# A change to a kernel

A Trainium2 kernel in Tile. Each change is traced through the code before it is run; then its result is given, and at the end why.

## The inputs

From the reference program:

~~~python
D_MODEL = 1024
BATCH = 1
SEQ = 256
DEPTH = 2
N_MIXERS = 2
N_ATTN_LAYERS = (DEPTH + 1) // 2
N_SSM_LAYERS = DEPTH // 2
D_FF = 2816
ATTN_HEADS = 16
ATTN_HEAD_DIM = 64
KV_RANK = 256
IDX_HEADS = 8
IDX_HEAD_DIM = 64
TOPK_MAX = 256
Q_BLOCK = 128
ATTN_Q_DIM = ATTN_HEADS * ATTN_HEAD_DIM
ATTN_IN = ATTN_Q_DIM + KV_RANK + IDX_HEADS * IDX_HEAD_DIM + IDX_HEAD_DIM + IDX_HEADS
SSM_INNER = 2 * D_MODEL
SSM_HEAD_DIM = 64
SSM_HEADS = SSM_INNER // SSM_HEAD_DIM
SSM_GROUPS = 4
SSM_STATE = 128
SSM_CONV = 4
SSM_CHUNK = 128
SSM_CONV_DIM = SSM_INNER + 2 * SSM_GROUPS * SSM_STATE
SSM_IN = SSM_INNER + SSM_CONV_DIM + SSM_HEADS
DEEPNORM_ALPHA = (2.0 * DEPTH) ** 0.25
DEEPNORM_BETA = (8.0 * DEPTH) ** -0.25
LN_EPS = 1e-5
RMS_EPS = 1e-6
kernel_name = 'hybrid_dsa_ssd_macaron_deepnorm'
~~~

The reference program's inputs, by name, type and shape:

~~~text
x: float32 [1, 256, 1024]
ln_g: float32 [2, 3, 1024]
ln_b: float32 [2, 3, 1024]
ffn1_w_in: float32 [2, 1024, 5632]
ffn1_w_out: float32 [2, 2816, 1024]
ffn2_w_in: float32 [2, 1024, 5632]
ffn2_w_out: float32 [2, 2816, 1024]
attn_w_in: float32 [1, 1024, 1864]
attn_kv_norm: float32 [1, 256]
attn_w_uk: float32 [1, 16, 64, 256]
attn_w_uv: float32 [1, 16, 256, 64]
attn_w_out: float32 [1, 1024, 1024]
ssm_w_in: float32 [1, 1024, 5152]
ssm_conv_w: float32 [1, 4, 3072]
ssm_conv_b: float32 [1, 3072]
ssm_dt_bias: float32 [1, 32]
ssm_a_log: float32 [1, 32]
ssm_d: float32 [1, 32]
ssm_norm_g: float32 [1, 2048]
ssm_w_out: float32 [1, 2048, 1024]
~~~

## The kernel

This version passes the check below. Parts that the changes do not touch are left out, as marked.

~~~python
from contextlib import ExitStack
import numpy as np
import concourse.bass as bass
import concourse.tile as tile
from concourse import mybir
from concourse._compat import with_exitstack
from concourse.masks import make_identity
F32 = mybir.dt.float32
F32R = mybir.dt.float32r
AF = mybir.ActivationFunctionType
ALU = mybir.AluOpType
AX = mybir.AxisListType
D = 1024
SEQ = 256
DEPTH = 2
DK = D // 128
FF = 2816
NJ = FF // 128
HEADS = 16
HD = 64
KVR = 256
IH = 8
TOPK = 64
INNER = 2048
SH = 32
SG = 4
ALPHA = (2.0 * DEPTH) ** 0.25
LN_EPS = 1e-5
RMS_EPS = 1e-6
MASKED = -1e30
TAKEN = -3e38
OQ, OC, OQI, OKI, OWI = 0, 1024, 1280, 1792, 1856
OZ, OXS, OB, OCC, ODT = 0, 2048, 4096, 4608, 5120
NA_ATTN = KVR + IH + HD
class Plan:
    def __init__(self):
        self.raws, self.forms = [], []
    def raw(self, a):
        self.raws.append(a)
        return len(self.raws) - 1
    def append(self, a):
        self.forms.append((self.raw(a), None, False))
        return self.forms[-1][0]
    def sum(self, r, other, dma=False):
        self.forms.append((r, other, dma))
WIDE = 2
LAG = 6
SEVEN = (8, 12, 16)
MOST = 2500
def ffn_steps():
    steps, j, o = [], 2 * WIDE, 0
    while j < NJ:
        kind, n = ('S', 4) if j in SEVEN else ('R', 1)
        j += n
        outs = list(range(o, min(o + 4, max(o, j - LAG))))
        o += len(outs)
        steps.append((kind, j - n, outs))
    assert o == NJ - LAG, o
    return steps
def ffn_units(ws, wi, wo, wide, lag, last=True):
    def colblk(c0):
        return wi[:, c0:c0 + 128]
    def ktile(blk):
        n = blk.shape[1]
        return blk.reshape(DK, 128, n).transpose(1, 0, 2)
    def out_unit(j):
        ws.append(wo[j * 128:(j + 1) * 128])
# ... lines 68 to 73 left out
    def quarter(j, kh):
        blk = np.concatenate([wi[:, j * 128:(j + 2) * 128], wi[:, FF + j * 128:FF + (j + 2) * 128]], axis=1)
        t = ktile(blk)
        return [t[:, k:k + 2].reshape(128, -1) for k in (4 * kh, 4 * kh + 2)]
# ... lines 78 to 80 left out
            def out():
                o = outs.pop(0)
                if o is not None:
                    out_unit(o)
# ... lines 85 to 107 left out
def a_units(ws, blk, per):
    t = blk.reshape(DK, 128, -1).transpose(1, 0, 2)
    for k in range(0, DK, per):
        n = min(per, DK - k)
        ws.append(t[:, k:k + n].reshape(128, -1))
def b_units(ws, wi, c0, n):
    for c in range(c0, c0 + n * 128, 128):
        ws.append(wi[:, c:c + 128].reshape(DK, 128, 128).transpose(1, 0, 2).reshape(128, -1))
# ... lines 116 to 129 left out
    def zcol(g):
        return wi[:, OZ + g * 512:OZ + (g + 1) * 512]
    def out(g, k0, k1):
        for k in range(4 * g + k0, 4 * g + k1):
            ws.append(wo[k * 128:(k + 1) * 128])
    def xs(g, i0, i1):
        b_units(ws, wi, OXS + g * 512 + i0 * 128, i1 - i0)
# ... lines 137 to 150 left out
WARM = 3
FILL = 2
def all_units(v):
    ws = Plan()
    ffn_units(ws, v['ffn1_w_in'][0], v['ffn1_w_out'][0], WIDE, LAG)
    attn_units(ws, v['attn_w_in'][0], v['attn_w_uk'][0], v['attn_w_uv'][0], v['attn_w_out'][0])
    ffn_units(ws, v['ffn2_w_in'][0], v['ffn2_w_out'][0], WIDE, LAG, False)
    ffn_units(ws, v['ffn1_w_in'][1], v['ffn1_w_out'][1], WIDE, LAG, False)
    ssd_units(ws, v['ssm_w_in'][0], v['ssm_w_out'][0])
    ffn_units(ws, v['ffn2_w_in'][1], v['ffn2_w_out'][1], WIDE, LAG, False)
    return ws
class Weights:
# ... lines 163 to 169 left out
        self.scale = {}
# ... lines 171 to 183 left out
    def parts(self, u):
        w = self.widths[self.forms[u][0]]
        return [(0, w // 2), (w // 2, w // 2)] if u == 0 else [(0, w)]
    def load(self):
        r = self.loaded
        w = self.widths[r]
        t = self.raw_tile("raw")
        for c, n in self.parts(0) if r == 0 else [(0, w)]:
            self.nc.sync.dma_start(t[:, c:c + n], bass.AP(tensor=self.src.tensor, offset=self.offs[r] + c,
                                                          ap=[[w, 128], [1, n]]))
        self.raw[r] = t
        self.loaded += 1
    def used(self, r):
        self.uses[r] -= 1
        if not self.uses[r]:
            self.raw.pop(r)
            self.dead += 1
    def owe(self, cols):
        self.debt += cols
    def product(self):
        self.debt = max(self.debt - 2400, 0)
    def add(self, u):
        r, other, _ = self.forms[u]
        self.nc.gpsimd.dma_start(self.raw[r], self.raw[other], accum_op=ALU.add)
        self.used(other)
        self.added.add(u)
        self.adds.remove(u)
    def early(self):
        for u in self.adds[:8]:
            r, other, _ = self.forms[u]
            form, use = self.prior[u]
            if max(r, other) < self.loaded and max(form, -1) < self.made and form not in self.late \
                    and (use is None or use < self.summed):
                self.add(u)
# ... lines 218 to 233 left out
    def sums(self, ahead=2):
        self.early()
        while self.summed < min(self.n, self.made + ahead):
            u = self.summed
            form = self.prior[u][0]
            if self.forms[u][1] is not None and u not in self.added and (form >= self.made or form in self.late):
                return
            self.sum()
        self.early()
    def make(self, between=None):
# ... lines 244 to 249 left out
        h = self.sp.tile([128, 1024], F32R, name=f"wh{u}", tag="wh", bufs=self.slots)
        lo = self.sp.tile([128, 1024], F32R, name=f"wl{u}", tag="wl", bufs=self.slots)
# ... lines 252 to 267 left out
    def lows(self, keep=0):
        while len(self.late) > max(keep, 0):
            u = self.late.pop(0)
            h, lo = self.hl[u]
            r = self.forms[u][0]
            raw = self.raw[r]
            for c, n in self.parts(u):
                s = slice(c, c + n)
                if u in self.scale:
                    self.nc.vector.scalar_tensor_tensor(lo[:, s], raw[:, s], self.scale[u], h[:, s].bitcast(F32),
                                                        op0=ALU.mult, op1=ALU.subtract)
                else:
                    self.nc.vector.tensor_sub(lo[:, s], raw[:, s], h[:, s].bitcast(F32))
            self.used(r)
        self.prefetch()
    def prefetch(self):
        while self.loaded < self.nraw and self.loaded < self.dead + self.raws:
            self.load()
    def highs(self, n=1):
        while n and self.made < self.n and self.made < self.done + self.slots:
            self.make()
            n -= 1
    def pump(self, n=1, now=False, most=None):
        now = now or not self.defer
        if not now:
            self.lows()
        while n and self.made < self.n and self.made < self.done + self.slots:
            if most is not None and self.debt > most and self.made > self.done + 5:
                break
            self.make()
            n -= 1
        if now:
            self.lows()
        else:
            self.sums()
    def get(self, u):
        while self.made <= u:
            assert self.made < self.done + self.slots, (u, self.done)
            self.make()
        if u in self.late:
            self.lows(len(self.late) - 1 - self.late.index(u))
        return self.hl[u]
    def retire(self, upto):
        for u in [u for u in self.hl if u < upto]:
            self.free(u)
    def free(self, u):
        self.hl.pop(u)
        self.done += 1
def head_banks(n, per, base=0):
    return [[base + b + p + 2 * i for i in range(per)] for b in range(0, n, 2 * per) for p in range(2)]
def bcast_rows(ap, off, n):
    return bass.AP(tensor=ap.tensor, offset=ap.offset + off, ap=[[0, 128], [1, n]])
@with_exitstack
def trunk_kernel(ctx: ExitStack, tc: tile.TileContext, widths, forms, x, ln_g, ln_b, wts, kvg, convp,
                 dt_bias, a_log, d_skip, norm_g, out):
    nc = tc.nc
    SLOTS, RAWS = 10, 4
    consts = ctx.enter_context(tc.tile_pool(name="consts", bufs=1))
    ring = ctx.enter_context(tc.tile_pool(name="ring", bufs=1))
    wk = ctx.enter_context(tc.tile_pool(name="wk", bufs=1))
    dram = ctx.enter_context(tc.tile_pool(name="dram", bufs=1, space=bass.MemoryType.DRAM))
    psum = ctx.enter_context(tc.tile_pool(name="psum", bufs=1, space=bass.MemoryType.PSUM))
    ctx.enter_context(tc.manual_schedule())
    cnt = [0]
    def nm(s):
        cnt[0] += 1
        return f"{s}_{cnt[0]}"
    def f4(s):
        return wk.tile([128, 1024], F32, name=nm(s), tag="f4", bufs=12)
    def f2(s):
        return wk.tile([128, 512], F32, name=nm(s), tag="f2", bufs=9)
    def f1(s):
        return wk.tile([128, 256], F32, name=nm(s), tag="f1", bufs=6)
    def r2(s):
        return wk.tile([128, 512], F32R, name=nm(s), tag="r2", bufs=10)
    def tiny(s, n=32):
        return wk.tile([128, n], F32, name=nm(s), tag=f"tiny{n}", bufs=14 if n == 32 else 4)
    def consts_w(s):
        return wk.tile([128, 64], F32, name=nm(s), tag="sp" + s, bufs=1)
    def pmm():
        return psum.tile([128, 512], F32, name=nm("pmm"), tag="pmm", bufs=2)
    spare = [0]
    def pspare(n):
        spare[0] = (spare[0] + 1) % (n + 2)
        if spare[0] < 2:
            return pmm()
        a, b = divmod(spare[0] - 2, 2)
        return psum.tile([128, 512], F32, name=nm("psp"), tag=f"acc{a}{b}", bufs=1)
    def ptr():
        return psum.tile([128, 512], F32, name=nm("ptr"), tag="ptr", bufs=2)
    W = Weights(nc, f4, ring, wts, widths, forms, SLOTS, RAWS)
    xs_ = [consts.tile([128, D], F32, name=f"x{t}") for t in range(2)]
    def load_x(eng, t, hf):
        c = slice(hf * 512, (hf + 1) * 512)
        eng.dma_start(xs_[t][:, c], x[0, t * 128:(t + 1) * 128, c])
# ... lines 363 to 370 left out
    half = consts.tile([128, 1], F32, name="half")
    nc.vector.memset(half, 0.5)
    nc.scalar.activation(half, half, AF.Silu)
    ident = consts.tile([128, 128], F32, name="ident")
    make_identity(nc, ident)
    warm = ptr()
    def warm_up(n):
        for i in range(n):
            nc.tensor.transpose(warm[:, (i % 4) * 128:(i % 4 + 1) * 128], ident, ident)
    warm_up(10)
    tri = consts.tile([128, 128], F32, name="tri")
# ... lines 382 to 384 left out
    after = consts.tile([128, 128], F32, name="after")
    nc.gpsimd.memset(after, 1.0)
    nc.gpsimd.affine_select(after, after, pattern=[[-1, 128]], compare_op=ALU.is_gt, fill=0.0,
                            base=0, channel_multiplier=1)
    cbias = consts.tile([128, 128], F32, name="cbias")
# ... lines 390 to 392 left out
    mhalf = consts.tile([128, 1], F32, name="mhalf")
    nc.gpsimd.memset(mhalf, -0.5)
    kvg_sb = consts.tile([128, 2], F32, name="kvg_sb")
    nc.gpsimd.dma_start(kvg_sb, kvg)
    convp_sb = consts.tile([128, 5, 24], F32, name="convp_sb")
    nc.gpsimd.dma_start(convp_sb, convp)
    dtb = consts.tile([128, SH], F32, name="dtb")
    nc.gpsimd.dma_start(dtb, bcast_rows(dt_bias, 0, SH))
    al = consts.tile([128, SH], F32, name="al")
    nc.gpsimd.dma_start(al, bcast_rows(a_log, 0, SH))
    ng_sb = consts.tile([128, 16], F32, name="ng_sb")
    nc.gpsimd.dma_start(ng_sb, norm_g)
    dsk = consts.tile([128, SH], F32, name="dsk")
    nc.gpsimd.dma_start(dsk, bcast_rows(d_skip, 0, SH))
    def rsqrt_pool(src, eps):
        n = src.shape[1]
        e = tiny("rse")
        nc.gpsimd.tensor_scalar(e[:, :n], src, float(eps), None, op0=ALU.add)
        o = tiny("rs")
        nc.gpsimd.tensor_tensor(o[:, :n], e[:, :n], mhalf.to_broadcast([128, n]) if n > 1 else mhalf, op=ALU.pow)
        return o[:, :n]
    def split_psum(H, L, ps):
        nc.scalar.copy(H, ps)
        nc.vector.tensor_sub(L, ps, H.bitcast(F32))
    def mm3(ps, lh, ll, rh, rl, first, last, on=False):
        nc.tensor.matmul(ps, lh, rh, start=first, stop=False, skip_group_check=on)
        nc.tensor.matmul(ps, lh, rl, start=False, stop=False, skip_group_check=on)
        nc.tensor.matmul(ps, ll, rh, start=False, stop=last, skip_group_check=on)
    class XT:
        def __init__(self, ff=False):
            self.ff, self.ps, self.forms = ff, {}, {}
            self.HL = wk.tile([128, DK, 2 * SEQ], F32R, name=nm("xT"), tag="xT", bufs=1)
            self.H, self.L = self.HL[:, :, :SEQ], self.HL[:, :, SEQ:]
        def fill(self, t, hfs=(0, 1)):
            for hf in hfs:
                if self.ff:
                    ps = self.ps[t, hf] = psum.tile([128, 512], F32, name=nm("pxT"), tag=f"acc{t}{hf}", bufs=1)
                else:
                    ps = ptr()
                for i in range(4):
                    k = 4 * hf + i
                    nc.tensor.transpose(ps[:, i * 128:(i + 1) * 128], xs_[t][:, k * 128:(k + 1) * 128], ident)
                sl = (slice(None), slice(4 * hf, 4 * hf + 4), slice(t * 128, (t + 1) * 128))
                split_psum(self.H[sl], self.L[sl], ps.rearrange("p (k t) -> p k t", k=4))
        def sums(self, i):
# ... lines 438 to 440 left out
            def high(name, o):
                self.forms[name] = [wk.tile([128, 512], F32R, name=nm("xf"), tag="f2", bufs=9) for _ in range(2)]
                nc.scalar.copy(self.forms[name][0], o)
            def low(name, o):
                nc.vector.tensor_sub(self.forms[name][1], o, self.forms[name][0].bitcast(F32))
# ... lines 446 to 466 left out
        def side(self, name):
            if name in self.forms:
                H, L = self.forms[name]
                return lambda k: (H[:, k * 128:(k + 1) * 128], L[:, k * 128:(k + 1) * 128])
            t, c = int(name[1]) - 1, int(name[2]) - 1
            sl = slice(t * 128, (t + 1) * 128)
            return lambda k: (self.H[:, 4 * c + k, sl], self.L[:, 4 * c + k, sl])
    def load_ln(i):
        g, b = f4("lng"), f4("lnb")
        nc.gpsimd.dma_start(g, bcast_rows(ln_g, i * D, D))
        nc.gpsimd.dma_start(b, bcast_rows(ln_b, i * D, D))
        return g, b
    def layernorm(t, acc, c, gb, store=False, rest=None, mid=None, pre=None):
        g, b = gb
        st = tiny("st")
        x_ = xs_[t]
        def add(c0, c1, a):
            nc.vector.scalar_tensor_tensor(x_[:, c0:c1], a, c / ALPHA, x_[:, c0:c1], op0=ALU.mult, op1=ALU.add)
# ... lines 485 to 494 left out
        mv = tiny("mv", 16)
# ... lines 496 to 499 left out
        hs = [slice(0, 512), slice(512, D)]
        def center(sl):
            nc.vector.scalar_tensor_tensor(x_[:, sl], x_[:, sl], mv[:, 0:1], g[:, sl],
                                           op0=ALU.subtract, op1=ALU.mult)
        def scale(sl):
            nc.vector.scalar_tensor_tensor(x_[:, sl], x_[:, sl], rstd, b[:, sl], op0=ALU.mult, op1=ALU.add)
            if store:
                nc.sync.dma_start(out[0, t * 128:(t + 1) * 128, sl], x_[:, sl])
# ... lines 508 to 516 left out
    def accs(only=None):
        return {t: [psum.tile([128, 512], F32, name=nm("acc"), tag=f"acc{t}{h}", bufs=1) for h in range(2)]
                for t in range(2) if only in (None, t)}
    def proj_a(ps, xT, t, u0, n, per, retire, k0=0, k1=DK):
        for k in range(k0, k1):
            H, L = W.get(u0 + k // per)
            c = (k % per) * n
            sl = slice(t * 128, (t + 1) * 128)
            mm3(ps, xT.H[:, k, sl], xT.L[:, k, sl], H[:, c:c + n], L[:, c:c + n], k == 0, k == DK - 1)
            if retire and (k % per == per - 1 or k == DK - 1):
                W.retire(u0 + k // per + 1)
    def proj_b(ps, xT, u, retire=True):
        H, L = W.get(u)
        for k in range(DK):
            c = slice(k * 128, (k + 1) * 128)
            mm3(ps, H[:, c], L[:, c], xT.H[:, k, :], xT.L[:, k, :], k == 0, k == DK - 1)
        if retire:
            W.retire(u + 1)
    def proj_w(ps, xT, u):
        H, L = W.get(u)
        for k in range(DK):
            nc.tensor.matmul(ps, H[:, k * 128:(k + 1) * 128], xT.HL[:, k, :], start=k == 0, stop=False)
        for k in range(DK):
            nc.tensor.matmul(ps[:, :SEQ], L[:, k * 128:(k + 1) * 128], xT.H[:, k, :], start=False, stop=k == DK - 1)
        W.retire(u + 1)
    def out_k(acc, t, lh, ll, u, first, last):
        H, L = W.get(u)
        for hf in range(2):
            c = slice(hf * 512, (hf + 1) * 512)
            mm3(acc[t][hf], lh, ll, H[:, c], L[:, c], first, last)
    def tail(acc, c, gb, ks, u, lhs, first, last, hook=None, early=0, ff=False):
# ... lines 548 to 554 left out
        for t in range(2):
            for s, (i, hf) in enumerate(order[t]):
# ... lines 557 to 561 left out
                H, L = W.get(u + i)
# ... lines 563 to 573 left out
            if t and last:
                rest = pmm()[:, :256]
                for q, ps in enumerate((acc[t][1][:, :256], rest)):
                    ws = slice(512 + q * 256, 768 + q * 256)
                    for i, k in enumerate(ks):
                        H, L = W.get(u + i)
# ... lines 580 to 587 left out
    def ffn(xT, u0, ln_i, first=False, last=False, ff=False):
# ... lines 589 to 596 left out
        def later(f, d=1):
            while len(queue) < d:
                queue.append([])
            queue[d - 1].append(f)
        def items():
            for f in queue.pop(0) if queue else []:
                f()
        def step(n=2):
            items()
            W.pump(n, most=MOST)
        def tr(t, w, h):
            pt = psum.tile([128, 512], F32, name=nm("pht"), tag=f"acc1{t}", bufs=1) if w < WIDE else ptr()
            for i in range(2):
                nc.tensor.transpose(pt[:, i * 128:(i + 1) * 128], h[:, i * 128:(i + 1) * 128], ident)
            v = pt[:, :256].rearrange("p (j t) -> p j t", j=2)
            sl = (slice(None), slice(None), slice(t * 128, (t + 1) * 128))
            H, L = [a[w].rearrange("p (j t) -> p j t", j=2)[sl] for a in (hH, hL)]
            nc.scalar.copy(H, v)
            return lambda: nc.vector.tensor_sub(L, v, H.bitcast(F32))
        def glu(t, w, c, sil=None):
            g, h = (c[:, :256], c[:, 256:]) if sil is None else (sil, f1("h"))
            nc.scalar.activation(g, c[:, :256], AF.Silu)
            def mul():
                nc.vector.tensor_mul(h, c[:, 256:], g)
                W.owe(800)
                later(lambda: later(tr(t, w, h)), 4 if w < WIDE and not first else 2)
            later(mul)
        def wide(t, w, ps, k0, k1):
            proj_a(ps, xT, t, u + 4 * w, 512, 2, t == 1, k0, k1)
# ... lines 626 to 677 left out
        def lhs(j, t):
            s = slice((j % 2) * 256 + t * 128, (j % 2) * 256 + (t + 1) * 128)
            return hH[j // 2][:, s], hL[j // 2][:, s]
        def out_pieces(jjs):
            nonlocal u
            for jj in jjs:
                if not acc:
                    acc.update(accs())
                for t in range(2):
                    out_k(acc, t, *lhs(jj, t), u, jj == 0, False)
                W.product()
                u += 1
                W.retire(u)
                step()
        def product(ps, name, first):
            nonlocal u
            side = xT.side(name)
            for k in range(4):
                H, L = W.get(u + k // 2)
                c = slice((k % 2) * 512, (k % 2 + 1) * 512)
                mm3(ps, *side(k), H[:, c], L[:, c], first and not k, k == 3, not first)
            u += 2
            W.product()
            W.retire(u)
        def one(j):
# ... lines 703 to 706 left out
            H, L = [a[j // 2][:, (j % 2) * 256:(j % 2 + 1) * 256] for a in (hH, hL)]
            g, h = f1("gate"), f1("h")
            def half(o):
                nonlocal u
                ps = bank()
                proj_w(ps, xT, u)
                W.product()
                u += 1
                nc.scalar.copy(o, ps[:, SEQ:])
                return lambda: nc.vector.tensor_add(o, ps[:, :SEQ], o)
            def mul():
                nc.vector.tensor_mul(h, h, g)
                W.owe(1400)
                later(lambda: nc.scalar.copy(H, h))
                later(lambda: nc.vector.tensor_sub(L, h, H.bitcast(F32)), 2)
# ... lines 722 to 727 left out
        def seven(j, outs):
            outs = outs + [None] * (4 - len(outs))
            def out():
                o = outs.pop(0)
                if o is not None:
                    out_pieces([o])
# ... lines 734 to 736 left out
            X, Y, Z = pmm(), pmm(), None
            c1, c2 = f4("c1"), f4("c2")
            p1, u2, u3, y5 = c1[:, :512], c1[:, 512:], c2[:, :512], c2[:, 512:]
            def c12():
                nc.vector.tensor_sub(u2, Y, u2)
                W.owe(600)
                later(lambda: glu(0, w + 1, u2))
            def c22():
                nc.vector.tensor_sub(y5, y5, u3)
                W.owe(600)
                later(lambda: glu(1, w + 1, y5))
            def c11():
                nc.vector.tensor_add(p1, Z, p1)
                W.owe(600)
                later(lambda: glu(0, w, p1))
            product(X, "A11", True)
            product(Y, "Q1", True)
            nc.scalar.copy(p1, X)
            nc.scalar.copy(y5, Y)
            step(4)
            out()
            product(Y, "Q4", False)
            step()
            product(X, "S2", False)
            nc.scalar.copy(u2, X)
            later(c12)
            step()
            out()
            product(X, "S3", False)
            nc.scalar.copy(u3, X)
            later(c22)
            step()
            Z = ptr()
            product(Z, "A12", True)
            later(c11)
            step()
# ... lines 773 to 788 left out
    def attention(xT, u, ln_i):
        kiT = f1("kiT")
        cT = [r2("cT") for _ in range(2)]
        qiT = f4("qiT")
        lt, ki, qs, ss = {}, {}, {}, {}
        uq = u + 3
        def latent(t):
            ps = pmm()
            proj_a(ps[:, :NA_ATTN], xT, t, u, NA_ATTN, 3, t == 1)
            lt[t] = f2("lt")
            nc.scalar.copy(lt[t][:, :NA_ATTN], ps[:, :NA_ATTN])
            sq = f1("sq")
            ss[t] = tiny("ss")
            nc.scalar.activation(sq, lt[t][:, :KVR], AF.Square, accum_out=ss[t][:, 0:1])
        def latent_norm(t):
            nc.vector.tensor_scalar(ss[t][:, 1:2], ss[t][:, 0:1], 1.0 / KVR, None, op0=ALU.mult)
            rc = rsqrt_pool(ss[t][:, 1:2], RMS_EPS)
            ki[t] = f1("ki")
            nc.vector.tensor_copy(ki[t][:, :128].rearrange("p (a d) -> p a d", a=2),
                                  lt[t][:, KVR + IH:NA_ATTN][:, None, :].to_broadcast([128, 2, HD]))
            wi = lt[t][:, KVR:KVR + IH]
            nc.vector.tensor_scalar(wi, wi, IH ** -0.5, None, op0=ALU.mult)
            nc.vector.tensor_scalar(lt[t][:, :KVR], lt[t][:, :KVR], rc, None, op0=ALU.mult)
        def qi_wide(t, k0, k1, ps):
            proj_a(ps, xT, t, uq, 512, 2, t == 1, k0, k1)
            if k1 == DK:
                qs[t] = f2("qs")
                nc.scalar.copy(qs[t], ps)
        def latent_tr(t):
            ts_ = slice(t * 128, (t + 1) * 128)
            pt = ptr()
            for i in range(2):
                nc.tensor.transpose(pt[:, i * 128:(i + 1) * 128], lt[t][:, i * 128:(i + 1) * 128], ident)
            nc.tensor.transpose(pt[:, 256:384], ki[t][:, :128], ident)
            cf = f1("cf")
            for i in range(2):
                nc.vector.tensor_scalar(cf[:, i * 128:(i + 1) * 128], pt[:, i * 128:(i + 1) * 128],
                                        kvg_sb[:, i:i + 1], None, op0=ALU.mult)
            nc.vector.tensor_copy(kiT[:, ts_], pt[:, 256:384])
            cv = [c.rearrange("p (r s) -> p r s", r=2)[:, :, ts_] for c in cT]
            cfv = cf.rearrange("p (r s) -> p r s", r=2)
            nc.scalar.copy(cv[0], cfv)
            nc.vector.tensor_sub(cv[1], cfv, cv[0].bitcast(F32))
        def qi_tr(t):
            pt = ptr()
            for i in range(4):
                nc.tensor.transpose(pt[:, i * 128:(i + 1) * 128], qs[t][:, i * 128:(i + 1) * 128], ident)
            nc.scalar.copy(qiT.rearrange("p (k t) -> p k t", k=4)[:, :, t * 128:(t + 1) * 128],
                           pt.rearrange("p (k t) -> p k t", k=4))
        latent(0)
# ... lines 839 to 845 left out
        W.raws = 4
        W.defer = True
        W.pump(3)
        ps = pmm()
# ... lines 850 to 858 left out
        def score_pair(t, b):
# ... lines 860 to 863 left out
            hss = head_banks(IH, per)[2 * b:2 * b + 2]
            ps = [ptr(), ptr()]
            for i in range(per):
                for q in range(2):
                    h = hss[q][i]
                    p0 = (h % 2) * 64
                    nc.tensor.matmul(ps[q][:, i * nk:(i + 1) * nk],
                                     qiT[p0:p0 + 64, (h // 2) * 256 + t * 128:(h // 2) * 256 + (t + 1) * 128],
                                     kiT[p0:p0 + 64, :nk], start=True, stop=True)
            rs = [f2("ridx"), f2("ridx")]
            for q in range(2):
                nc.scalar.activation(rs[q], ps[q], AF.Relu, scale=HD ** -0.5)
            return t, hss, rs
        def score_sum(t, hss, rs):
            nk = 128 * (t + 1)
            sc = score[t]
            for q in range(2):
                for i, h in enumerate(hss[q]):
                    w = lt[t][:, KVR + h:KVR + h + 1]
                    rh = rs[q][:, i * nk:(i + 1) * nk]
                    if h == 0:
                        if t:
                            nc.vector.tensor_scalar(sc[:, :128], rh[:, :128], w, None, op0=ALU.mult)
                        nc.vector.scalar_tensor_tensor(sc[:, nk - 128:nk], rh[:, nk - 128:], w, cbias,
                                                       op0=ALU.mult, op1=ALU.add)
                    else:
                        nc.vector.scalar_tensor_tensor(sc[:, :nk], rh, w, sc[:, :nk], op0=ALU.mult, op1=ALU.add)
        def topk(t, r0, r1):
            nk = 128 * (t + 1)
            sc = score[t]
            for r in range(r0, r1):
                m8 = tiny("m8")
                nc.vector.max(out=m8[:, :8], in_=sc[:, :nk])
                nc.vector.match_replace(out=sc[:, :nk], in_to_replace=m8[:, :8], in_values=sc[:, :nk],
                                        imm_value=TAKEN)
            if r1 == TOPK // 8:
                m = mb[t] = f1("mb")
                nc.vector.tensor_scalar(m[:, :nk], sc[:, :nk], -2e38, MASKED, op0=ALU.is_gt, op1=ALU.mult)
                nc.vector.tensor_add(m[:, nk - 128:nk], m[:, nk - 128:nk], cbias)
        kT = [f4("kT") for _ in range(2)]
# ... lines 904 to 906 left out
        def q_tile(i):
            ps = pspare(2)
            uu = u + i if i < 4 else u + 4 + i
            proj_b(ps[:, :256], xT, uu, False)
            nc.scalar.copy(qv[i // 4][:, i % 4, :], ps[:, :256])
            W.free(uu)
            W.pump(2 if i < 4 else 1)
        def k_pair(m2):
            ps = pspare(2)
            for i in range(2):
                m = 2 * m2 + i
                for r in range(2):
                    H, L = W.get(uk + r)
                    c = slice(m * 128, (m + 1) * 128)
                    rs = slice(r * 256, (r + 1) * 256)
                    mm3(ps[:, i * 256:(i + 1) * 256], H[:, c], L[:, c], cT[0][:, rs], cT[1][:, rs], r == 0, r == 1)
            nc.scalar.copy(kT[m2 // 2][:, (m2 % 2) * 512:(m2 % 2 + 1) * 512], ps)
        def v_half(t, hf):
            ps = pspare(2)
            c = slice(hf * 512, (hf + 1) * 512)
            for r in range(2):
                H, L = W.get(uv + r)
                s = slice(r * 256 + t * 128, r * 256 + (t + 1) * 128)
                mm3(ps, cT[0][:, s], cT[1][:, s], H[:, c], L[:, c], r == 0, r == 1)
            nc.scalar.copy(v[t][:, c], ps)
        sums = [tiny("sums") for _ in range(2)]
        rsum = [tiny("rsum") for _ in range(2)]
        oT, po, lgs, pTs = {}, {}, {}, {}
        def pair_heads(t, hf, b):
            return head_banks(8, 512 // (128 * (t + 1)), 8 * hf)[2 * b:2 * b + 2]
        def logits(t, hf, b, now=True):
            hss = pair_heads(t, hf, b)
            nk, per = 128 * (t + 1), len(hss[0])
            bank = pmm if t else lambda: pspare(2)
            ps = [bank(), bank()]
            for i in range(per):
                for q in range(2):
                    h = hss[q][i]
                    p0, hp = (h % 2) * 64, h // 2
                    nc.tensor.matmul(ps[q][:, i * nk:(i + 1) * nk],
                                     qv[hp // 4][p0:p0 + 64, hp % 4, t * 128:(t + 1) * 128],
                                     kT[hp // 4][p0:p0 + 64, (hp % 4) * 256:(hp % 4) * 256 + nk],
                                     start=True, stop=True)
            mx = tiny("mx")
            lgs[t, hf, b] = lg = [f2("lg"), f2("lg")]
            for q in range(2):
                for i, h in enumerate(hss[q]):
                    c = slice(i * nk, (i + 1) * nk)
                    nc.vector.tensor_tensor_reduce(out=lg[q][:, c], in0=ps[q][:, c], in1=mb[t][:, :nk],
                                                   scale=-(HD ** -0.5), scalar=3e38, op0=ALU.add, op1=ALU.min,
                                                   accum_out=mx[:, h:h + 1])
                if now:
                    exps(t, hss[q], lg[q], mx)
            return lambda: [exps(t, hss[q], lg[q], mx) for q in range(2)]
        def exps(t, hs, lg, mx):
            nk = 128 * (t + 1)
            for i, h in enumerate(hs):
                c = slice(i * nk, (i + 1) * nk)
                nc.scalar.activation(lg[:, c], lg[:, c], AF.Exp, bias=mx[:, h:h + 1], scale=-1.0,
                                     accum_out=sums[t][:, h:h + 1])
        def normalise(t, hf, b):
            hss = pair_heads(t, hf, b)
            nk = 128 * (t + 1)
            s = slice(hss[0][0], hss[1][-1] + 1)
            nc.vector.reciprocal(rsum[t][:, s], sums[t][:, s])
            for q in range(2):
                for i, h in enumerate(hss[q]):
                    c = slice(i * nk, (i + 1) * nk)
                    nc.vector.tensor_scalar(lgs[t, hf, b][q][:, c], lgs[t, hf, b][q][:, c], rsum[t][:, h:h + 1], None,
                                            op0=ALU.mult)
        def p_tr(t, hf, b):
            pTs[t, hf, b] = []
            for lg in lgs.pop((t, hf, b)):
                pt = ptr()
                for i in range(4):
                    nc.tensor.transpose(pt[:, i * 128:(i + 1) * 128], lg[:, i * 128:(i + 1) * 128], ident)
                pT = f2("pT")
                nc.scalar.copy(pT, pt)
                pTs[t, hf, b].append(pT)
        def pv(t, hf, b):
            hss = pair_heads(t, hf, b)
            if not b:
                po[t, hf] = psum.tile([128, 512], F32, name=nm("po"), tag=f"acc1{hf}", bufs=1)
            pT = pTs.pop((t, hf, b))
            for i in range(len(hss[0])):
                for kt in range(t + 1):
                    for q in range(2):
                        h = hss[q][i]
                        p0, j = (h % 2) * 64, h % 8 // 2
                        nc.tensor.matmul(po[t, hf][p0:p0 + 64, j * 128:(j + 1) * 128], v[kt][:, h * 64:(h + 1) * 64],
                                         pT[q][:, (i * (t + 1) + kt) * 128:(i * (t + 1) + kt + 1) * 128],
                                         start=kt == 0, stop=kt == t)
        def o_split(t, hf):
            oT[t, hf] = (r2("oH"), r2("oL"))
            split_psum(*oT[t, hf], po[t, hf])
        def lhs(k, t):
            s = slice((k % 4) * 128, (k % 4 + 1) * 128)
            H, L = oT[t, k // 4]
            return H[:, s], L[:, s]
        def out_part(k, hf, t):
            if not acc:
                acc.update(accs(0))
            H, L = W.get(uo + k)
            cs = slice(hf * 512, (hf + 1) * 512)
            mm3(acc[t][hf], *lhs(k, t), H[:, cs], L[:, cs], k == 0, k == 7)
        def out_both(k, t):
            for hf in range(2):
                out_part(k, hf, t)
# ... lines 1015 to 1091 left out
        acc[1] = [psum.tile([128, 512], F32, name=nm("acc"), tag="acc10", bufs=1)]
# ... lines 1093 to 1098 left out
        acc[1].append(psum.tile([128, 512], F32, name=nm("acc"), tag="acc11", bufs=1))
# ... lines 1100 to 1104 left out
        for hf in range(2):
            for k in range(4, 8):
                if hf and k == 4:
                    nxt = XT(True)
                    nxt.fill(0)
                    W.lows()
# ... lines 1111 to 1117 left out
    def ssd(xT, u, ln_i):
        zs = {}
        dtr = consts_w("dtr")
        dt, abc, acs = consts_w("dt"), tiny("abc"), {}
        adt = consts_w("adt")
        scr = dram.tile([2, SH, 128], F32, name="scr")
# ... lines 1124 to 1126 left out
        def soft_a():
            for t in range(2):
                v = dtr[:, t * 32:(t + 1) * 32]
                p.tensor_add(v, v, dtb)
            p.tensor_scalar(ab, dtr, 0.0, None, op0=ALU.min)
            p.tensor_scalar(dt, dtr, 0.0, None, op0=ALU.max)
            p.tensor_sub(ab, ab, dt)
        def soft_b():
            nc.scalar.activation(e, ab, AF.Exp)
            nc.scalar.activation(abc, al, AF.Exp)
            p.tensor_scalar(r, e, 2.0, None, op0=ALU.add)
            nc.vector.reciprocal(r, r)
            p.tensor_mul(r, r, e)
            p.tensor_mul(rr, r, r)
            p.tensor_scalar(s, rr, 2.0 / 15, 2.0 / 13, op0=ALU.mult, op1=ALU.add)
            for d in (11, 9, 7, 5, 3, 1):
                p.tensor_mul(s, s, rr)
                p.tensor_scalar(s, s, 2.0 / d, None, op0=ALU.add)
            p.tensor_mul(s, s, r)
            p.tensor_add(dt, dt, s)
            p.tensor_scalar(adt, dt, -1.0, None, op0=ALU.mult)
            for t in range(2):
                v = adt[:, t * 32:(t + 1) * 32]
                p.tensor_mul(v, v, abc)
        dend, eacs = tiny("dend"), tiny("eacs")
        def cumsums():
            pt = ptr()
            for t in range(2):
                v = adt[:, t * 32:(t + 1) * 32]
                nc.tensor.matmul(pt[:, t * 32:(t + 1) * 32], tri, v, start=True, stop=True)
                nc.tensor.matmul(pt[:32, 128 + t * 128:256 + t * 128], v, tri, start=True, stop=True)
            nc.tensor.matmul(pt[:, 64:96], after, adt[:, :32], start=True, stop=True)
            nc.scalar.activation(dend, pt[:, 64:96], AF.Exp)
            nc.scalar.activation(eacs, pt[:, 32:64], AF.Exp)
            at = f1("at")
            nc.vector.tensor_copy(at[:32], pt[:32, 128:384])
            nc.gpsimd.dma_start(scr.rearrange("t h l -> h t l"), at[:32].rearrange("p (t l) -> p t l", t=2))
            for t in range(2):
                acs[t] = tiny("acs")
                nc.vector.tensor_copy(acs[t], pt[:, t * 32:(t + 1) * 32])
        W.raws = 4
        W.defer = True
        first_out = u + 10 + 8 + 4 + 16 + 1
        for k in range(16):
            W.scale[first_out + (2 * k if k < 4 else 3 + k)] = ng_sb[:, k:k + 1]
        spare[0] = 0
        def z0(t, c):
            if not t and not c:
                zs[0] = f4("zs")
            ps = pspare(4)
            proj_a(ps[:, :272], xT, t, u + 3 * c, 272, 3, False)
            if t:
                for i in range(3):
                    W.free(u + 3 * c + i)
            if c == 0:
                nc.scalar.copy(dtr[:, t * 32:(t + 1) * 32], ps[:, :32])
                return lambda: nc.scalar.activation(zs[0][:, t * 512:t * 512 + 240], ps[:, 32:272], AF.Silu)
            return lambda: nc.scalar.activation(zs[0][:, t * 512 + 240:t * 512 + 512], ps[:, :272], AF.Silu)
        zps, turn = {}, [0]
        def xbank():
            turn[0] += 1
            return psum.tile([128, 512], F32, name=nm("pxs"), tag=("acc00", "acc01", "acc10")[turn[0] % 3], bufs=1)
        def z_half(g, t, i, uu):
            if not i:
                zps[t] = ptr() if t and g == 1 else pmm()
            ps = zps[t]
            for k in range(4 * i, 4 * i + 4):
                H, L = W.get(uu + k // 2)
                c = slice((k % 2) * 512, (k % 2 + 1) * 512)
                sl = slice(t * 128, (t + 1) * 128)
                mm3(ps, xT.H[:, k, sl], xT.L[:, k, sl], H[:, c], L[:, c], k == 0, k == DK - 1)
                if t and k % 2:
                    W.free(uu + k // 2)
            if i:
                if not t:
                    zs[g] = f4("zs")
                nc.scalar.activation(zs[g][:, t * 512:(t + 1) * 512], ps, AF.Silu)
        M, xsT = {}, {}
        def decay_load(t, g):
            M[t, g] = f4("M")
            nc.gpsimd.dma_start(M[t, g], scr[t:t + 1, g * 8:(g + 1) * 8, :].rearrange("o h l -> o (h l)")
                                .to_broadcast([128, 1024]))
        bT, cTt = f4("bT"), f4("cTt")
        late = []
        def flush():
            while late:
                nc.scalar.activation(*late.pop(0), AF.Silu)
        def conv(ps, i, out_t):
            w = convp_sb
            a = f1("cv")
            nc.scalar.activation(a, ps[:, :256], AF.Identity, bias=w[:, 4, i:i + 1], scale=w[:, 3, i:i + 1])
            flush()
            for s in range(1, 4):
                nc.vector.scalar_tensor_tensor(a[:, s:], ps[:, :256 - s], w[:, 3 - s, i:i + 1], a[:, s:],
                                               op0=ALU.mult, op1=ALU.add)
            late.append((out_t, a))
        def bc_tile(i):
            ps = xbank()
            proj_b(ps[:, :256], xT, u + 10 + i, False)
            W.free(u + 10 + i)
            dst = bT if i < 4 else cTt
            conv(ps, 16 + i, dst[:, (i % 4) * 256:(i % 4 + 1) * 256])
            W.pump(1 + i % 2)
        cbm = f4("cbm")
        btok = f2("btok")
        def b_tr():
            pt = pspare(4)
            for g in range(SG):
                nc.tensor.transpose(pt[:, g * 128:(g + 1) * 128], bT[:, g * 256:g * 256 + 128], ident)
            nc.scalar.copy(btok, pt)
        def cb(t):
            pt = pspare(4)
            for g in range(SG):
                c = slice(g * 256 + t * 128, g * 256 + (t + 1) * 128)
                nc.tensor.matmul(pt[:, g * 128:(g + 1) * 128], bT[:, c], cTt[:, c], start=True, stop=True)
            nc.vector.tensor_mul(cbm[:, t * 512:(t + 1) * 512].rearrange("p (g l) -> p g l", g=SG),
                                 pt.rearrange("p (g l) -> p g l", g=SG),
                                 tri[:, None, :].to_broadcast([128, SG, 128]))
        acc = {}
        def hv(ap):
            return ap.rearrange("p (h d) -> p h d", h=8)
        def hb(ap, g):
            return ap[:, g * 8:(g + 1) * 8][:, :, None].to_broadcast([128, 8, 64])
        def decay_seg(t, g, on_act=False):
            m = M[t, g]
            for h in range(8):
                hs = slice(h * 128, (h + 1) * 128)
                a = acs[t][:, g * 8 + h:g * 8 + h + 1]
                if on_act:
                    nc.scalar.activation(m[:, hs], m[:, hs], AF.Relu, bias=a, scale=-1.0)
                else:
                    nc.vector.tensor_scalar(m[:, hs], m[:, hs], a, 0.0, op0=ALU.subtract, op1=ALU.min)
        def decay_exp(t, g, on_act=False):
            nc.scalar.activation(M[t, g], M[t, g], AF.Exp, scale=-1.0 if on_act else 1.0)
        def decay_cb(t, g):
            mv = M[t, g].rearrange("p (h l) -> p h l", h=8)
            nc.vector.tensor_mul(mv, mv, cbm[:, None, t * 512 + g * 128:t * 512 + (g + 1) * 128]
                                 .to_broadcast([128, 8, 128]))
        yT = {}
        y, xd, xe, st, ss = {}, {}, {}, {}, {}
        def x_tok(t, g):
            if t:
                pt = ptr()
            elif g < 3:
                pt = psum.tile([128, 512], F32, name=nm("pxt"), tag="acc11", bufs=1)
            else:
                pt = pmm()
            for i in range(4):
                nc.tensor.transpose(pt[:, i * 128:(i + 1) * 128], xsT[g][i][:, t * 128:(t + 1) * 128], ident)
            y[t], xd[t] = f2("xdt"), f2("xtok")
            nc.vector.tensor_mul(hv(y[t]), hv(pt), hb(dt[:, t * 32:(t + 1) * 32], g))
            nc.vector.tensor_mul(hv(xd[t]), hv(pt), hb(dsk, g))
        def x_end(g):
            xe[g] = f2("xe")
            nc.vector.tensor_mul(hv(xe[g]), hv(y[0]), hb(dend, g))
        def diag(t, g):
            m = M.pop((t, g))
            py = ptr()
            for h in range(8):
                nc.tensor.matmul(py[:, h * 64:(h + 1) * 64], m[:, h * 128:(h + 1) * 128],
                                 y[t][:, h * 64:(h + 1) * 64], start=True, stop=True)
            return py
        def state(g):
            pst = ptr()
            nc.tensor.matmul(pst, btok[:, g * 128:(g + 1) * 128], xe[g], start=True, stop=True)
            st[g] = f2("st")
            nc.scalar.copy(st[g], pst)
        def carry(g):
            po = ptr()
            nc.tensor.matmul(po, cTt[:, g * 256 + 128:g * 256 + 256], st[g], start=True, stop=True)
            nc.vector.tensor_mul(hv(xe[g]), hv(po), hb(eacs, g))
            nc.vector.tensor_add(xd[1], xd[1], xe[g])
        def gate(t, g, py):
            nc.vector.tensor_add(y[t], py, xd[t])
            nc.vector.tensor_mul(y[t], y[t], zs[g][:, t * 512:(t + 1) * 512])
        def square(t):
            ss[t] = tiny("ss")
            nc.scalar.activation(xd[t], y[t], AF.Square, accum_out=ss[t][:, 0:1])
        def root(t):
            nc.vector.tensor_scalar(ss[t][:, 1:2], ss[t][:, 0:1], 1.0 / 512, None, op0=ALU.mult)
            ss[t] = rsqrt_pool(ss[t][:, 1:2], RMS_EPS)
        def norm(t):
            nc.scalar.activation(y[t], y[t], AF.Copy, scale=ss[t])
        def y_tr(t, g):
            pt = ptr()
            for i in range(4):
                nc.tensor.transpose(pt[:, i * 128:(i + 1) * 128], y[t][:, i * 128:(i + 1) * 128], ident)
            yT[g, t] = (r2("yH"), r2("yL"))
            split_psum(*yT[g, t], pt)
        def xs_tile(g, i, uu):
            if not i:
                xsT[g] = []
            ps = xbank() if g < 3 else pmm()
            proj_b(ps[:, :256], xT, uu, False)
            W.free(uu)
            o = wk.tile([128, 256], F32, name=nm("xsT"), tag="xsT", bufs=5)
            conv(ps, g * 4 + i, o)
            xsT[g].append(o)
            W.pump(1)
        def out_piece(k, uu):
            if not acc:
                acc.update(accs())
            for t in range(2):
                H, L = yT[k // 4, t]
                s = slice(k % 4 * 128, (k % 4 + 1) * 128)
                out_k(acc, t, H[:, s], L[:, s], uu, k == 0, False)
            W.free(uu)
            W.pump(1)
# ... lines 1335 to 1351 left out
        W.pump(2)
        uz = u + 6
        for i in range(8):
            bc_tile(i)
            if i == 5:
                cumsums()
                for t in range(2):
                    decay_load(t, 0)
        u += 18
        for i in range(4):
            xs_tile(0, i, u + i)
            if i == 0:
                b_tr()
                cb(0)
                cb(1)
        decay_seg(0, 0)
        z_half(1, 1, 1, uz)
        flush()
        x_tok(0, 0)
        x_tok(1, 0)
        decay_seg(1, 0)
        decay_exp(0, 0)
        decay_exp(1, 0)
        W.lows()
        u += 4
        py = {}
        for g in range(SG):
            if g < 2:
                f = [lambda i=i: xs_tile(g + 1, i, u + i) for i in range(4)]
                f += [lambda t=t, i=i: (z_half(g + 2, t, i, u + 4), W.pump(1)) for t in range(2) for i in range(2)]
            elif g == 2:
                x3 = [lambda i=i: xs_tile(3, i, u + 2 * i) for i in range(4)]
                o0 = [lambda i=i: out_piece(i, u + 2 * i + 1) for i in range(4)]
                f = [x3[0], x3[1], o0[0], x3[2], o0[1], x3[3], o0[2], o0[3]]
            else:
                f = [lambda i=i: out_piece(4 + i, u + i) for i in range(6)]
            f[0]()
            if g:
                x_tok(0, g)
                x_tok(1, g)
            else:
                decay_cb(0, 0)
                decay_cb(1, 0)
            x_end(g)
            f[1]()
            f[2]()
            py[0] = diag(0, g)
            state(g)
            gate(0, g, py[0])
            if g < 3:
                decay_load(0, g + 1)
            f[3]()
            carry(g)
            square(0)
            root(0)
            py[1] = diag(1, g)
            gate(1, g, py[1])
            if g < 3:
                decay_load(1, g + 1)
            f[4]()
            square(1)
            root(1)
            norm(0)
            if g < 3:
                decay_seg(0, g + 1)
            f[5]()
            y_tr(0, g)
            norm(1)
            if g < 3:
                decay_seg(1, g + 1)
                f[6]()
                flush()
                y_tr(1, g)
                decay_exp(0, g + 1)
                decay_exp(1, g + 1)
                f[7]()
                decay_cb(0, g + 1)
                decay_cb(1, g + 1)
                W.lows()
                u += 8
        u += 6
        def late_y():
            y_tr(1, 3)
        def lhs(k, t):
            H, L = yT[k // 4, t]
            s = slice(k % 4 * 128, (k % 4 + 1) * 128)
            return H[:, s], L[:, s]
        gb = load_ln(ln_i)
        return u + 6, tail(acc, 1.0, gb, list(range(10, 16)), u, lhs, False, False, late_y, ff=True)
    xT = XT(True)
    u, xT = ffn(xT, 0, 0, first=True)
    u, xT = attention(xT, u, 1)
    u, xT = ffn(xT, u, 2, ff=True)
    u, xT = ffn(xT, u, 3)
    u, xT = ssd(xT, u, 4)
    u, _ = ffn(xT, u, 5, last=True)
    assert u == W.n, (u, W.n)
_ARGS = ['x', 'ln_g', 'ln_b', 'wts', 'kvg', 'convp', 'dt_bias', 'a_log', 'd_skip', 'norm_g']
def kernel(**inputs):
# ... lines 1451 to 1467 left out
    for name in _ARGS:
        a = np.ascontiguousarray(host[name])
        arrays[f"in_{name}_dram"] = a
        args.append(nc.dram_tensor(f"in_{name}_dram", a.shape, _mybir.dt.from_np(a.dtype),
                                   kind="ExternalInput").ap())
    args.append(nc.dram_tensor("out_0_dram", (1, SEQ, D), _mybir.dt.from_np(np.dtype('float32')),
# ... lines 1474 to 1479 left out
~~~

## The check

Each version is built for the chip and then run in the instruction-level simulator with its race detector on. The run must end, and the outputs must be finite and agree with the reference within bounds. A version can fail by a data race, a semaphore race, a deadlock, NaN or inf, wrong values, a read of memory that it has not written, or a refusal by the build. The simulator fills memory that was never written with NaN and refuses most reads of bytes that still belong to an earlier tile. Tile gives a tile its slot at its first write; tiles of one tag take their slots in the order in which the code first writes them, while other ready work may be reordered; a deadlock over slots is found when the kernel is built.

## Change 1, to the kernel above

~~~diff
--- before.py
+++ after.py
@@ -1163,7 +1163,7 @@
             nc.gpsimd.dma_start(scr.rearrange("t h l -> h t l"), at[:32].rearrange("p (t l) -> p t l", t=2))
             for t in range(2):
                 acs[t] = tiny("acs")
-                nc.vector.tensor_copy(acs[t], pt[:, t * 32:(t + 1) * 32])
+                nc.vector.tensor_scalar(acs[t], pt[:, t * 32:(t + 1) * 32], -1.0, None, op0=ALU.mult)
         W.raws = 4
         W.defer = True
         first_out = u + 10 + 8 + 4 + 16 + 1
@@ -1247,21 +1247,15 @@
             return ap.rearrange("p (h d) -> p h d", h=8)
         def hb(ap, g):
             return ap[:, g * 8:(g + 1) * 8][:, :, None].to_broadcast([128, 8, 64])
-        def decay_seg(t, g, on_act=False):
+        def decay_exp(t, g):
             m = M[t, g]
             for h in range(8):
                 hs = slice(h * 128, (h + 1) * 128)
-                a = acs[t][:, g * 8 + h:g * 8 + h + 1]
-                if on_act:
-                    nc.scalar.activation(m[:, hs], m[:, hs], AF.Relu, bias=a, scale=-1.0)
-                else:
-                    nc.vector.tensor_scalar(m[:, hs], m[:, hs], a, 0.0, op0=ALU.subtract, op1=ALU.min)
-        def decay_exp(t, g, on_act=False):
-            nc.scalar.activation(M[t, g], M[t, g], AF.Exp, scale=-1.0 if on_act else 1.0)
+                nc.scalar.activation(m[:, hs], m[:, hs], AF.Exp, bias=acs[t][:, g * 8 + h:g * 8 + h + 1])
         def decay_cb(t, g):
             mv = M[t, g].rearrange("p (h l) -> p h l", h=8)
-            nc.vector.tensor_mul(mv, mv, cbm[:, None, t * 512 + g * 128:t * 512 + (g + 1) * 128]
-                                 .to_broadcast([128, 8, 128]))
+            nc.vector.scalar_tensor_tensor(mv, mv, 1.0, cbm[:, None, t * 512 + g * 128:t * 512 + (g + 1) * 128]
+                                           .to_broadcast([128, 8, 128]), op0=ALU.min, op1=ALU.mult)
         yT = {}
         y, xd, xe, st, ss = {}, {}, {}, {}, {}
         def x_tok(t, g):
@@ -1364,12 +1358,10 @@
                 b_tr()
                 cb(0)
                 cb(1)
-        decay_seg(0, 0)
         z_half(1, 1, 1, uz)
         flush()
         x_tok(0, 0)
         x_tok(1, 0)
-        decay_seg(1, 0)
         decay_exp(0, 0)
         decay_exp(1, 0)
         W.lows()
@@ -1412,17 +1404,14 @@
             square(1)
             root(1)
             norm(0)
-            if g < 3:
-                decay_seg(0, g + 1)
             f[5]()
             y_tr(0, g)
             norm(1)
             if g < 3:
-                decay_seg(1, g + 1)
+                flush()
+                decay_exp(0, g + 1)
                 f[6]()
-                flush()
                 y_tr(1, g)
-                decay_exp(0, g + 1)
                 decay_exp(1, g + 1)
                 f[7]()
                 decay_cb(0, g + 1)
~~~

### Trace

1. The diff, hunk by hunk.
- Hunk 1, `cumsums`: `acs[t]` (tag tiny32, [128,32]) now receives −1 × `pt[:, t*32:(t+1)*32]` (PSUM tag ptr) through `tensor_scalar` on VectorE.
- Hunk 2a: `decay_seg` is removed. `decay_exp` becomes 8 ScalarE Exp activations, each in place on `m[:, hs]` ([128,128] of `M[t,g]`, tag f4), with bias `acs[t][:, g*8+h]`.
- Hunk 2b: `decay_cb` becomes `scalar_tensor_tensor` computing min(mv, 1.0) × `cbm`.
- Hunk 3: the prologue calls `decay_seg(0,0)` and `decay_seg(1,0)` are removed.
- Hunk 4: the loop calls of `decay_seg` are removed. `flush()` and `decay_exp(0,g+1)` move ahead of `f[6]()`.

2. Meaning of the values. `tri` is filled in left-out lines. `matmul(pt[:, t*32:...], tri, v)` gives out[l,h] = Σ_s tri[s,l]·adt[s,h]. `after` keeps 1 where partition − column > 0, so `dend[l]` = exp(Σ_{s>l} adt), the decay to the end of the chunk. That matches `tri[s,l]` = 1 for s ≤ l, an inclusive cumulative sum cs. `adt` = −dt × `abc`, with dt a softplus (positive) and `abc` = exp(`al`) (positive). So cs falls along the sequence. `matmul(pt[:32, ...], v, tri)` gives cs[h,l], which goes through `scr` and is broadcast to all partitions by `decay_load`. Hence `M[s, h*128+l]` = cs[l,h], and the old `acs[s,h]` = cs[s,h].

3. The old path: `tensor_scalar(m, m, a, 0.0, subtract, min)` gives min(cs[l]−cs[s], 0), then Exp. The argument is never positive and the result lies in [0,1]. `cbm` carries `tri[:, None, :]`, which zeroes s > l.

4. The new path, sign check. An activation computes func(scale·in + bias). With the default scale of 1 and bias −cs[s], it gives exp(cs[l]−cs[s]). For l ≥ s the argument is ≤ 0 and equals the old one. On the diagonal it is 0 up to rounding between the two matmuls, and min(·,1.0) caps it. The lower triangle therefore agrees with the old values. The only printed readers of `acs` were in `decay_seg`; `eacs` and `dend` read `pt` directly, so the negation reaches nothing else that is printed.

5. Is the upper triangle still bounded? For l < s the argument is cs[l]−cs[s] = Σ_{l<j≤s} dt_j·A_h > 0, and the clamp that held it at 0 is gone from before the Exp. The largest case is s = 127, l = 0: 127 terms. fp32 overflows once the argument exceeds about 88.7, so the mean dt·A per step has to stay under 88.7/127 ≈ 0.70 for every one of 32 heads in both chunks.
- Sample numbers: A = 16, dt = 0.05 gives 0.8 × 127 ≈ 102, which overflows. A = 8, dt = 0.1 gives the same 102. A = 1, dt = 0.01 gives 1.3, which is finite.
- `setup_inputs` is not printed, so the draws of `a_log` and `dt_bias` are not known. dt also includes the projected input `dtr` inside the softplus, which raises its mean above softplus(`dtb`).
- The series in `soft_b` runs to a 2/15 term in r = e/(2+e), so it is written for e up to 1, that is |dtr| near 0 and dt near 0.69. With such a dt any A above 1 crosses the bound. This is a hint about the range, not proof.
One head among 32 over the bound is enough: `m[:, hs]` then holds +inf, written to SBUF by the Exp.

6. What follows the inf? `decay_cb` computes min(inf, 1.0) = 1.0, then multiplies by `cbm`, which is 0 (finite CB × tri 0) at those places. The result is 0, so the matmul in `diag` sees finite operands and the arithmetic repairs itself, provided the Exp saturates to +inf and not NaN. The Trainium skill, "ScalarE activation tables: per-element evaluation and per-set limits", states that large inputs select a high saturation cubic. It gives no value for exp there. But the inf lives in `M` between `decay_exp` and `decay_cb`: it is the output of one instruction and the input of the next. A failure by NaN or inf includes one on the way, so this intermediate counts wherever instruction results are tested for finiteness. Whether the simulator tests them, the Trainium skill does not say.

7. Operand legality. The bias is a [128,1] fp32 SBUF pointer, the form `exps` also has with `bias=mx[:, h:h+1]`; the Trainium skill, "ScalarE: Activation LUTs", allows such per-partition bias operands. Index range: g = 0, h = 0 gives column 0; g = 3, h = 7 gives column 31 of 32. `hs` ends at 1024, the width of f4. The `scalar_tensor_tensor` has in0 and out [128,8,128] and in1 a broadcast of `cbm` columns t·512+g·128 onward; for t = 1, g = 3 these are 896 to 1024, inside the tile. Both SBUF inputs start at partition 0, so the start-partition rule holds. A limit on three-dimensional operands for this instruction is not stated by the Trainium skill; a refusal at build remains a small open risk. Hunk 1 has one PSUM input and an immediate, written to SBUF in fp32.

8. Who writes before the moved reads? `decay_load(0,g+1)` follows `gate(0,g)` and `decay_load(1,g+1)` follows `gate(1,g)`, both earlier in the same trip than the two `decay_exp` calls. For g = 0 the loads sit in the `bc_tile` loop at i == 5, after `cumsums()`. The first reader of the DMA's data changes from VectorE to ScalarE, and the first reader of `acs` too. Tile derives these waits from the accesses, as it did for the removed block; no hand-written semaphore goes with `decay_seg`.

9. Lifetime of `acs` in tag tiny32 (14 slots). The last read moves from `decay_seg(1,3)` in trip g = 2 to `decay_exp(1,3)` in the same trip. Between the two points lie `f[6]` = `out_piece` and `y_tr`, and neither calls `tiny`. For `acs[0]` the last read moves past `f[5]` and `norm(1)`, again with no `tiny` call. The slot count is unchanged.

10. The moved `flush()`. In trips g = 0 and 1 the four `xs_tile` calls are f[0] to f[3], and f[6] is a `z_half`. In trip g = 2, x3[3] is f[5] and f[6] is `o0[2]`. So the last `late.append` always comes before the new `flush()`, and every `xsT[g+1][3]` is written before `x_tok(0,g+1)` reads it. On ScalarE the order becomes norm, Silu, 8 Exp, Silu of `z_half` and so on, which adds table loads but no new dependency cycle: each Exp waits only on an earlier DMA and on `acs`.

11. Weighing. Shapes, slots, ordering and the lower-triangle values close. What stays open is step 5: the Exp now runs on positive sums of up to 127 terms, and one fast-decaying head overflows it. The final outputs would be cleaned by `op0=ALU.min` with 1.0, which is the route to a pass, together with small dt·A. A build refusal of the 3-D operand ranks lower. The forecast is that inf appears in `M` at a `decay_exp` and the run fails there.

Verdict before the run: it produces NaN or inf (chance of passing: 36 in 100).

### Result

The version produced NaN or inf.

~~~text
NonfiniteError: dt.float32@M_837_6853_set+640:[[1024, 128], [1, 128]]_acted has 452 nonfinite elements, 2.7587890625%
~~~

## Trying a fix

Step 5 found this fault. In the message, `[[1024, 128], [1, 128]]` is one `m[:, hs]` of `M`, +640 is `h` = 5, and 452 of its 16384 elements are 2.7587890625%. The clamp must come before `AF.Exp`; one whole-tile minimum supplies it and keeps the biased Exp.

~~~diff
--- before.py
+++ after.py
@@ -1250,4 +1250,7 @@
         def decay_exp(t, g):
             m = M[t, g]
+            mv = m.rearrange("p (h l) -> p h l", h=8)
+            nc.vector.scalar_tensor_tensor(mv, acs[t][:, g * 8:(g + 1) * 8][:, :, None].to_broadcast([128, 8, 128]),
+                                           -1.0, mv, op0=ALU.mult, op1=ALU.min)
             for h in range(8):
                 hs = slice(h * 128, (h + 1) * 128)
~~~

With `acs` holding -cs[s], the minimum leaves min(cs[l], cs[s]) in `M`, so adding the bias gives at most 0 and Exp cannot overflow. Values at l >= s stay as they were. The instruction adds no tile, and its accesses give the waits between the DMA, VectorE and ScalarE. The new risks are a broadcast first operand in three dimensions and a later fault hidden by the inf; both look small. Chance of passing: 91 in 100.

The patched version passed the check.

The run confirms that a clamp before each Exp removes the inf and that the outputs agree; the patched version was not run on a chip. The patch cures the fault. It gives up part of the change: VectorE again works on each `M` before its Exp, one instruction in place of the former eight, and the Exp waits for it. The later `op0=ALU.min` with 1.0 was left in; no run tested it as removable.

## Why change 1 failed

The deciding rule comes from the message: the result of a single activation is tested for finiteness, so a clamp in a later instruction is too late. The passing kernel was protected by `op0=ALU.subtract, op1=ALU.min` with 0.0 in `decay_seg`, which ran before the Exp.

On a chip, min(+inf, 1.0) × 0 would give 0 (not run), but what exp gives there at large finite inputs is not shown, so harm is unsettled.

The trace in hindsight. Step 5 decided it, and step 6 followed the inf into `M` ahead of `decay_cb`. Step 10 is false on one point that did not bear on the result: in trips g = 0 and 1, `f[6]` is the `z_half` call with i = 0 and issues no Silu, so both groups of 8 Exp run before the Silu of `f[7]`. Silu and Exp alternate as often as before, and the move adds no table load.

Step 2 inferred `tri` from `after`, since its fill is left out. Step 5 guessed the range of dt·A, since `setup_inputs` is not printed; the nonfinite elements settle that one head crosses the bound. The doubt of step 7 is settled for the build, which accepted the three-dimensional `scalar_tensor_tensor`, and in the patched version one with a broadcast first operand as well. Whether the final outputs of the failing version would have been right was not run. The patched version's outputs agree with the reference within the bounds.

To carry over. When a change moves a clamp from before an Exp to after it, bound the argument over the whole tile, including the part that a mask zeroes later: a sum above about 88.7 overflows fp32, and the check tests the activation's own result.
